# A change to a kernel

A Trainium2 kernel in raw Bass. Each change is traced through the code before it is run; then its result is given, and at the end why.

## The inputs

From the reference program:

~~~python
D_MODEL = 1024
BATCH = 1
SEQ = 1024
DEPTH = 1
HEAD_DIM = 64
DSA_HEADS = 8
IDX_HEADS = 8
IDX_DIM = 64
TOPK_MAX = 256
SWA_HEADS = 8
SWA_KV_HEADS = 2
WINDOW = 128
BLOCK = 128
MEM_TOKENS = 256
MEM_HEADS = 4
MEM_HEAD_DIM = D_MODEL // MEM_HEADS
D_MIX = (DSA_HEADS + SWA_HEADS) * HEAD_DIM
D_FF = 4 * D_MODEL
ROPE_THETA = 10000.0
LN_EPS = 1e-5
DEEPNORM_ALPHA = (2.0 * DEPTH) ** 0.25
DEEPNORM_BETA = (8.0 * DEPTH) ** -0.25
IN_SIZES = (DSA_HEADS * HEAD_DIM, HEAD_DIM, HEAD_DIM,
            IDX_HEADS * IDX_DIM, IDX_DIM, IDX_HEADS,
            SWA_HEADS * HEAD_DIM, SWA_KV_HEADS * HEAD_DIM, SWA_KV_HEADS * HEAD_DIM)
IN_COLS = sum(IN_SIZES)
kernel_name = "hymba_dsa_swa_sink_deepnorm_layer"
_drawn_inputs = setup_inputs
def setup_inputs(seed: int = 0) -> dict:
    key = jax.random.key(seed)
    ks = jax.random.split(key, 20)
    f32 = jnp.float32
    n = lambda k, shape, s: jax.random.normal(k, shape, f32) * s
    x = n(ks[0], (BATCH, SEQ, D_MODEL), 1.0)
    mem = n(ks[1], (BATCH, MEM_TOKENS, D_MODEL), 1.0)
    positions = jnp.broadcast_to(jnp.arange(SEQ, dtype=jnp.int32)[None, :], (BATCH, SEQ))
    return {
        "x": x,
        "mem": mem,
        "positions": positions,
        "w_in": n(ks[2], (DEPTH, D_MODEL, IN_COLS), D_MODEL ** -0.5),
        "b_in": n(ks[3], (DEPTH, IN_COLS), 0.01),
        "swa_sinks": n(ks[4], (DEPTH, SWA_HEADS), 0.5),
        "w_o": n(ks[5], (DEPTH, D_MIX, D_MODEL), D_MIX ** -0.5 * DEEPNORM_BETA),
        "ln1_g": 1.0 + n(ks[6], (DEPTH, D_MODEL), 0.02),
        "ln1_b": n(ks[7], (DEPTH, D_MODEL), 0.02),
        "wq_mem": n(ks[8], (DEPTH, D_MODEL, D_MODEL), D_MODEL ** -0.5),
        "wk_mem": n(ks[9], (DEPTH, D_MODEL, D_MODEL), D_MODEL ** -0.5),
        "wv_mem": n(ks[10], (DEPTH, D_MODEL, D_MODEL), D_MODEL ** -0.5),
        "wo_mem": n(ks[11], (DEPTH, D_MODEL, D_MODEL), D_MODEL ** -0.5 * DEEPNORM_BETA),
        "ln2_g": 1.0 + n(ks[12], (DEPTH, D_MODEL), 0.02),
        "ln2_b": n(ks[13], (DEPTH, D_MODEL), 0.02),
        "w_up": n(ks[14], (DEPTH, D_MODEL, D_FF), D_MODEL ** -0.5 * DEEPNORM_BETA),
        "w_down": n(ks[15], (DEPTH, D_FF, D_MODEL), D_FF ** -0.5 * DEEPNORM_BETA),
        "ln3_g": 1.0 + n(ks[16], (DEPTH, D_MODEL), 0.02),
        "ln3_b": n(ks[17], (DEPTH, D_MODEL), 0.02),
    }
def setup_inputs(seed=0):
    import zlib
    import numpy as np
    out = dict(_drawn_inputs(seed))
    spreads = {}
    factors = {'b_in': 8.0,
     'swa_sinks': 8.0,
     'ln1_g': 2.723,
     'ln1_b': 2.851,
     'ln2_g': 7.972,
     'ln2_b': 7.419,
     'ln3_g': 8.168,
     'ln3_b': 8.213}
    for name, (base, spread) in spreads.items():
        noise = np.random.default_rng([zlib.crc32(name.encode()), seed]).standard_normal(out[name].shape)
        drawn = base * np.exp(spread * noise) if base else spread * noise
        out[name] = __import__('jax').numpy.asarray(drawn.astype(out[name].dtype))
    for name, factor in factors.items():
        out[name] = (out[name] * factor).astype(out[name].dtype)
    return out
~~~

## The kernel

This version passes the check below. Parts that the changes do not touch are left out, as marked.

~~~python
import numpy as np
import concourse.bass as bass
from concourse import mybir
from concourse.alu_op_type import AluOpType as ALU
from contextlib import ExitStack
# ... lines 6 to 11 stand in the diff
SEQ = 1024
D = 1024
FF = 4096
HEAD = 64
HEADS = 8
MEM = 256
MEM_HEADS = 4
MEM_HEAD = D // MEM_HEADS
TOPK = 256
NT = SEQ // P
NK = D // P
HALF = 512
ALPHA = 2.0 ** 0.25
LN_EPS = 1e-5
SCALE = HEAD ** -0.5
# ... lines 27 to 33 stand in the diff
C_V, C_K, C_IQ, C_DQ, C_SQ = 0, 1, 2, 4, 6
C_MEM = 8
C_MIX = C_MEM + 4 * MEM_HEADS
C_G = C_MIX + 4
C_U = C_G + 4
C_MLP = C_U + 4
# ... lines 40 to 49 left out
    for j, what in enumerate(("dkik", "sk")):
        units += [(C_K, j, (what, 0), hf) for hf in range(2)]
    for chunk, what in ((C_IQ, "iq"), (C_DQ, "dq"), (C_SQ, "sq")):
# ... lines 53 to 55 left out
ROPE = rope_units()
N_ROPE_FIRST = 4 + 8
BIAS_COLUMN = {("dkik", 0): 0, ("sk", 0): 1}
# ... lines 59 to 62 left out
HEAD_ROW = {"keys": 0, "iq": 2 * P, "D": 6 * P, "S": 10 * P}
IDX = [(i, h) for i in range(FIRST_TOPK_TILE, NT) for h in range(HEADS)]
ATT = [("S", i, h) for i in range(NT) for h in range(HEADS)]
ATT += [("D", i, h) for i in range(NT) for h in range(HEADS)]
def keys_of(unit):
    kind, i, _ = unit
    if kind == "D":
        return 0, i + 1
    return (i - 1, 2) if i else (0, 1)
# ... lines 72 to 78 stand in the diff
L_DOWN = L_GEMM + 3 * 2 * NT
T_ROT = 0
T_ATT = []
_n = T_ROT + len(ROPE)
for _u in ATT:
    T_ATT.append(_n)
# ... lines 85 to 90 stand in the diff
        last[c] = ("A", A_ROPE + r)
    for h in range(MEM_HEADS):
        for what, use in enumerate((0, 1, 5, 9)):
            last[C_MEM + 4 * h + what] = ("A", A_MEM + 10 * h + use)
# ... lines 95 to 106 left out
def build_layer(nc, a):
    def place(name, shape, dtype, kb):
        return nc.alloc_sbuf_tensor_at(name, shape, dtype, offset=base + int(kb * 1024))
    base = (nc.sbuf_base + 63) // 64 * 64
    ctx = ExitStack()
    with ctx:
        def sem(name):
            return ctx.enter_context(nc.semaphore(name))
# ... lines 115 to 130 left out
        roped = [place(f"roped{s}", [P, HALF], F32, 156 + 2 * s) for s in range(2)]
        score, at = {}, 160.0
        for i in range(FIRST_TOPK_TILE, NT):
            score[i] = place(f"score{i}", [P, (i + 1) * P], F32, at)
# ... lines 135 to 141 stand in the diff
        b_v = place("b_v", [P, V_COLS], F32, 120)
        act_hi = place("act_hi", [P, NT, NK, P], F32R, 112)
        act_lo = place("act_lo", [P, NT, NK, P], F32R, 144)
        v_all = place("v_all", [P, NT, V_COLS], F32, 176.5)
# ... lines 146 to 149 left out
        prob = [place(f"prob{s}", [P, SEQ], F32, 183 + 4 * s) for s in range(2)]
        kv_hi = [place(f"kv_hi{s}", [P, 2, MEM], F32R, 191 + 4 * s) for s in range(2)]
        kv_lo = [place(f"kv_lo{s}", [P, 2, MEM], F32R, 193 + 4 * s) for s in range(2)]
        stage_out = [place(f"stage_out{s}", [P, HALF], F32, 199 + 2 * s) for s in range(2)]
# ... lines 154 to 162 stand in the diff
        x_res = [place(f"x_res{s}", [P, HALF], F32, 200.5 + 2 * s) for s in range(2)]
        p_work = [place(f"p_work{s}", [P, HALF], F32, 200.5 + 2 * s) for s in range(2)]
        hid_hi = [place(f"hid_hi{s}", [P, 2, HALF], F32R, 176.5 + 8 * s) for s in range(2)]
        hid_lo = [place(f"hid_lo{s}", [P, 2, HALF], F32R, 180.5 + 8 * s) for s in range(2)]
# ... lines 167 to 188 left out
        ring_l = [ctx.enter_context(nc.psum_tensor(f"ring_l{s}", [P, 2 * HALF], F32)) for s in range(2)]
        ring_t = [ctx.enter_context(nc.psum_tensor(f"ring_t{s}", [P, HALF], F32)) for s in range(2)]
        ring_a = [ctx.enter_context(nc.psum_tensor(f"ring_a{s}", [P, HALF], F32)) for s in range(2)]
        l_full, l_free = sems("l_full", 2), sems("l_free", 2)
        t_full, t_free = sems("t_full", 2), sems("t_free", 2)
        a_full, a_free = sems("a_full", 2), sems("a_free", 2)
        def freed(eng, sem2, n):
            if n >= 2:
                eng.wait_ge(sem2[n % 2], n // 2)
        def filled(eng, sem2, n):
            eng.wait_ge(sem2[n % 2], n // 2 + 1)
        def emptied(eng, sem2, n):
            eng.wait_ge(sem2[n % 2], n // 2 + 1)
        def chunk_used(eng, c):
            if c == C_V:
                eng.wait_ge(v_full, NT)
# ... lines 205 to 213 stand in the diff
                  ring_l[1][:, 0:HALF], ring_l[1][:, HALF:]]
        v_full = sem("v_full")
        v_done = sem("v_done")
        q_rounded = sem("q_rounded")
        q_split = sem("q_split")
        qk_stored = sems("qk_stored", 2)
        keys_in = sem("keys_in")
        q_in = sems("q_in", 3)
        consts_in = sem("consts_in")
        pos_in = sem("pos_in")
        mem_in = sem("mem_in")
        x_in = sems("x_in", NK)
        x_hi_done = sem("x_hi_done")
        x_lo_done = sem("x_lo_done")
        mem_hi_done = sem("mem_hi_done")
        mem_lo_done = sem("mem_lo_done")
        raw_in = sems("raw_in", 2)
        w_rounded = sem("w_rounded")
        w_ready = sem("w_ready")
        trig_steps = sem("trig_steps")
        trig_done = sem("trig_done")
        rope_done = sem("rope_done")
        relu_done = sem("relu_done")
        dve_step = sem("dve_step")
        kv_hi_done = sem("kv_hi_done")
        staged = sem("staged")
# ... lines 240 to 245 stand in the diff
        x_res_in = sems("x_res_in", 2)
        gb_in = sem("gb_in")
        bn_done = sem("bn_done")
        std_done = sem("std_done")
        ln_done = sem("ln_done")
        mem_bias_done = sem("mem_bias_done")
        mem_prob_done = sem("mem_prob_done")
        sq_done = sem("sq_done")
        hid_hi_done = sem("hid_hi_done")
        hid_ready = sem("hid_ready")
        out_done = sem("out_done")
        qk_dram = nc.dram_tensor("qk_dram", [2, 14 * P, SEQ], F32, kind="Internal").ap()
        g_dram = nc.dram_tensor("g_dram", [NK, P, D], F32, kind="Internal").ap()
        u_dram = nc.dram_tensor("u_dram", [NK, P, D], F32, kind="Internal").ap()
# ... lines 260 to 266 left out
        def source_of(c):
# ... lines 268 to 279 left out
            f, what = divmod(c - C_MLP, 2)
# ... lines 281 to 283 left out
        def _(sp):
            def load_gb(n):
                sp.dma_start(gamma[:], a["gamma"][n].partition_broadcast(P)).then_inc(gb_in, 16)
                sp.dma_start(beta[:], a["beta"][n].partition_broadcast(P)).then_inc(gb_in, 16)
            def load_queries(j):
                if j < NT - FIRST_TOPK_TILE:
                    row, i = HEAD_ROW["iq"], FIRST_TOPK_TILE + j
                    units = N_ROPE_FIRST
                else:
                    kind, i, _ = ATT[(j - (NT - FIRST_TOPK_TILE)) * HEADS]
                    row = HEAD_ROW[kind]
                    units = len(ROPE)
                for s in range(2):
                    sp.wait_ge(qk_stored[s], 32 * (units // 2))
                if j >= 3:
                    filled(sp, l_full, (j - 3) * HEADS + HEADS - 1)
                for part in range(2):
# ... lines 301 to 306 stand in the diff
                for j in range(4):
                    for part, key in enumerate((key_hi[j], key_lo[j])):
                        for half in range(2):
                            sp.dma_start(key[half * HEAD:(half + 1) * HEAD, :].bitcast(F32),
                                         qk_dram[part, j * HEAD:(j + 1) * HEAD, :]).then_inc(keys_in, 16)
            sp.dma_start(pos_i[:], a["positions"].partition_broadcast(P)).then_inc(pos_in, 16)
            sp.dma_start(inv_freq[:], a["inv_freq"]).then_inc(pos_in, 16)
            sp.dma_start(raw[0][:, 0:columns_of(0)], source_of(0)).then_inc(raw_in[0], 16)
            for k in range(NK):
                sp.dma_start(x_raw[k][:], a["x_t"][k]).then_inc(x_in[k], 16)
            sp.dma_start(b_v[:], a["bias_v"].partition_broadcast(P)).then_inc(consts_in, 16)
            sp.dma_start(sinks[:], a["sinks"].partition_broadcast(P)).then_inc(consts_in, 16)
# ... lines 319 to 342 stand in the diff
                    load_gb(1)
                if c == C_MLP + 2:
                    sp.wait_ge(ln_done, 2 * NT)
                    load_gb(2)
                sp.wait_ge(w_ready, c - 1)
                dst = raw[c % 2][:, 0:columns_of(c)]
                if C_G <= c < C_MLP:
                    dst = dst.rearrange("p (k n) -> p k n", k=4)
                sp.dma_start(dst, source_of(c)).then_inc(raw_in[c % 2], 16)
            for t in range(NT):
                sp.wait_ge(ln_done, 2 * NT + t + 1)
                sp.dma_start(a["out"][t], h_buf[:, t, :]).then_inc(out_done, 16)
            sp.wait_ge(out_done, 16 * NT)
        @block.gpsimd
        def _(pool):
            for c in range(N_CHUNKS):
                s, n = slot_of(c), columns_of(c)
                pool.wait_ge(raw_in[c % 2], 16 * (c // 2 + 1))
# ... lines 361 to 367 stand in the diff
                    .then_inc(w_rounded, 1)
                pool.wait_ge(w_rounded, c + 1)
                pool.tensor_tensor(w_lo[s][:, 0:n], raw[c % 2][:, 0:n], w_hi[s][:, 0:n].bitcast(F32),
                                   ALU.subtract).then_inc(w_ready, 1)
        @block.tensor
        def _(pe):
            def exact(dst, parts, first=True, final=True):
                for n, (lh, ll, rh, rl) in enumerate(parts):
                    pe.matmul(dst, lh, rh, start=(first and n == 0), stop=False)
                    pe.matmul(dst, lh, rl, start=False, stop=False)
                    last = pe.matmul(dst, ll, rh, start=False, stop=(final and n == len(parts) - 1))
                return last
            def parts_of(c, k):
                s, n = slot_of(c), columns_of(c)
                return [w[s][:, 0:n].rearrange("p (k n) -> p k n", k=k) for w in (w_hi, w_lo)]
            pe.wait_ge(w_ready, C_V + 1)
            wh, wl = parts_of(C_V, NK)
            for k in range(NK):
                pe.wait_ge(x_lo_done, k + 1)
                for t in range(NT):
                    tok = slice(t * P, (t + 1) * P)
                    mm = exact(v_bank[t][:, 0:V_COLS], [(x_hi[:, k, tok], x_lo[:, k, tok], wh[:, k, :], wl[:, k, :])],
# ... lines 390 to 419 left out
            def split_scores(dst, q, key, k0, width):
                for lo in range(0, width, HALF):
                    hi = min(lo + HALF, width)
                    pe.matmul(dst[:, lo:hi], q, key_hi[key][:, k0 + lo:k0 + hi], start=True, stop=False)
                    mm = pe.matmul(dst[:, lo:hi], q, key_lo[key][:, k0 + lo:k0 + hi], start=False, stop=True)
                return mm
            def index_scores(n):
                i, h = IDX[n]
                j = n // HEADS
                pe.wait_ge(keys_in, 16 * 16)
                pe.wait_ge(q_in[j % 3], 32 * (j // 3 + 1))
# ... lines 431 to 480 stand in the diff
                nk = keys_of(ATT[n])[1]
                pe.wait_ge(prob_done, n + 1)
                for g in range((nk + 3) // 4):
                    m = T_ATT[n] + g
                    freed(pe, t_free, m)
                    for j in range(4 * g, min(4 * g + 4, nk)):
                        mm = pe.transpose(ring_t[m % 2][:, (j % 4) * P:(j % 4 + 1) * P],
                                          prob[n % 2][:, j * P:(j + 1) * P], ident[:])
                    mm.then_inc(t_full[m % 2], 1)
# ... lines 490 to 506 stand in the diff
                    for j in range(4):
                        mm = pe.transpose(ring_t[(n + g) % 2][:, j * P:(j + 1) * P],
# ... lines 509 to 516 stand in the diff
                if stage == 1:
                    pe.wait_ge(mem_prob_done, NT + t + 1)
                    turn_tile(n, lambda k: p_store[:, t, k * P:(k + 1) * P] if k < 4
# ... lines 520 to 527 left out
            def product(g):
# ... lines 529 to 534 left out
                for kh in range(2):
                    wh, wl = parts_of(c + kh, 4)
                    mm = exact(ring_l[n % 2][:, 0:HALF],
# ... lines 538 to 541 left out
            def up(u):
# ... lines 543 to 548 left out
                for j in range(2):
                    n = A_UP + 2 * u + j
                    freed(pe, a_free, n)
                    col = slice(j * P, (j + 1) * P)
# ... lines 553 to 556 left out
            def down(u):
                f = u // 2
                wh, wl = parts_of(C_MLP + 2 * f + 1, 2)
                pe.wait_ge(w_ready, C_MLP + 2 * f + 2)
                pe.wait_ge(hid_ready, 2 * u + 2)
                for tt in range(4):
# ... lines 563 to 565 left out
                    for half in range(2):
                        col = slice(half * HALF, (half + 1) * HALF)
                        mm = exact(ring_l[n % 2][:, col],
                                   [(hid_hi[u % 2][:, j, tok], hid_lo[u % 2][:, j, tok],
                                     wh[:, j, col], wl[:, j, col]) for j in range(2)])
                    mm.then_inc(l_full[n % 2], 1)
            project_and_rotate(0, N_ROPE_FIRST)
# ... lines 573 to 581 stand in the diff
                if 0 <= n - 2 < len(ATT):
# ... lines 583 to 588 stand in the diff
                product(g)
                if g + 2 < NT:
                    turn_o(g + 2)
# ... lines 592 to 601 left out
        def _(act):
# ... lines 603 to 642 left out
            for n in range(len(IDX)):
                width = (IDX[n][0] + 1) * P
# ... lines 645 to 647 left out
            evacuate(N_ROPE_FIRST, len(ROPE))
            act.wait_ge(mem_in, 16)
            act.activation(mem_hi[:], mem_raw[:], ACT.Copy).then_inc(mem_hi_done, 1)
# ... lines 651 to 677 stand in the diff
                if n >= 2:
                    filled(act, t_full, T_ATT[n - 1] - 1)
                act.activation(prob[n % 2][:, 0:width], logit[n % 2][:, 0:width], ACT.Exp, scale=-1.0,
                               bias=neg_max[:, n:n + 1], accum_out=sums[:, n:n + 1]).then_inc(prob_done, 1)
            def move_probs(n):
                nk = keys_of(ATT[n])[1]
                if n >= 2:
                    multiplied(act, n - 2)
                for g in range((nk + 3) // 4):
                    m = T_ATT[n] + g
                    filled(act, t_full, m)
                    w = min(4, nk - 4 * g) * P
                    act.activation(prob_t[n % 2][:, g * HALF:g * HALF + w], ring_t[m % 2][:, 0:w],
                                   ACT.Copy).then_inc(t_free[m % 2], 1)
            def exp_sinks(tile):
# ... lines 693 to 698 stand in the diff
                    move_probs(n - 2)
                last = n - 3
                if last % HEADS == HEADS - 1 and 0 <= last and ATT[last][0] == "S":
                    exp_sinks(last // HEADS)
# ... lines 703 to 707 left out
            def load_x(g):
# ... lines 709 to 711 left out
                act.dma_start(x_res[g % 2][:], a["x"][t][:, ch * HALF:(ch + 1) * HALF])\
                    .then_inc(x_res_in[g % 2], 16)
            def root(n):
# ... lines 715 to 721 stand in the diff
            round_groups(T_O + 2, 1)
            for g in range(N_GEMM):
                stage, ch, t = g // (2 * NT), g // NT % 2, g % NT
                if stage == 1:
                    dst = p_store[:, t, :] if ch == 0 else p_work[t % 2][:]
# ... lines 727 to 730 left out
                    for hh in range(2):
                        col = slice(hh * MEM, (hh + 1) * MEM)
                        e = act.activation(dst[:, col], ring_l[n % 2][:, col], ACT.Exp, scale=MEM_SCALE,
                                           bias=mem_bias[g % 2][:, hh:hh + 1],
                                           accum_out=mem_sum[g % 2][:, hh:hh + 1])
# ... lines 736 to 772 left out
        def _(dve):
            steps = [0]
            def chain(ins):
                steps[0] += 1
                ins.then_inc(dve_step, 1)
                dve.wait_ge(dve_step, steps[0])
            def then(ins):
                steps[0] += 1
                ins.then_inc(dve_step, 1)
                return steps[0]
# ... lines 783 to 836 left out
            def index_sum(n):
                i, h = IDX[n]
                width = (i + 1) * P
                dve.wait_ge(relu_done, n + 1)
                src, w = ring_l[n % 2][:, 0:width], v_all[:, i, h:h + 1]
                if h == 0:
                    dve.wait_ge(v_done, NT)
                    dve.tensor_scalar(score[i][:], src, w, None, ALU.mult).then_inc(l_free[n % 2], 1)
                else:
                    emptied(dve, l_free, n - 1)
                    dve.scalar_tensor_tensor(out=score[i][:], in0=src, scalar=w, in1=score[i][:],
                                             op0=ALU.mult, op1=ALU.add).then_inc(l_free[n % 2], 1)
                if h == HEADS - 1:
                    emptied(dve, l_free, n)
                    chain(dve.tensor_scalar(score[i][:], score[i][:], IDX_SCALE, None, ALU.mult))
# ... lines 852 to 885 stand in the diff
            rotate_and_split(N_ROPE_FIRST, len(ROPE), 3.0)
# ... lines 887 to 899 stand in the diff
                    select_until(i)
                width = keys_of(ATT[n])[1] * P
                if kind == "S":
# ... lines 903 to 911 left out
                dve.tensor_tensor_reduce(logit[n % 2][:, 0:width], ring_l[m % 2][:, 0:width], mask,
                                         -SCALE, start, ALU.add, ALU.min, neg_max[:, n:n + 1])\
                    .then_inc(l_free[m % 2], 1)
# ... lines 915 to 940 stand in the diff
                last = n - 2
                if last >= 0 and last % HEADS == HEADS - 1 and last < NT * HEADS:
                    add_sinks(last // HEADS)
# ... lines 944 to 951 stand in the diff
                    dve.tensor_tensor(act_lo[:, t, 4 * g:4 * g + 4, :], ring_t[(n + g) % 2][:],
                                      act_hi[:, t, 4 * g:4 * g + 4, :].bitcast(F32), ALU.subtract)\
                        .then_inc(t_free[(n + g) % 2], 1)
            def moments(n, t):
                for half in range(2):
                    c = then(dve.bn_stats(bn[n % 2][:, half, :], h_buf[:, t, half * HALF:(half + 1) * HALF]))
                dve.wait_ge(dve_step, c)
                dve.bn_aggr(mean_var[n % 2][:], bn[n % 2][:]).then_inc(bn_done, 1)
            def norm(n, t):
# ... lines 961 to 963 left out
                c1 = then(dve.tensor_scalar(var_eps[:], mean_var[n % 2][:, 1:2], LN_EPS, None, ALU.add))
# ... lines 965 to 1125 left out
~~~

## The check

Each version is built for the chip and then run in the instruction-level simulator with its race detector on. The run must end, and the outputs must be finite and agree with the reference within bounds. A version can fail by a data race, a semaphore race, a deadlock, NaN or inf, wrong values, a read of memory that it has not written, or a refusal by the build. The simulator fills memory that was never written with NaN and refuses most reads of bytes that still belong to an earlier tile.

## Change 1, to the kernel above

~~~diff
--- before.py
+++ after.py
@@ -6,6 +6,8 @@
 F32 = mybir.dt.float32
 F32R = mybir.dt.float32r
 I32 = mybir.dt.int32
+U8 = mybir.dt.uint8
+U16 = mybir.dt.uint16
 ACT = mybir.ActivationFunctionType
 AX = mybir.AxisListType
 P = 128
@@ -27,7 +29,6 @@
 MEM_SCALE = MEM_HEAD ** -0.5
 IDX_SCALE = (HEAD ** -0.5) * (HEADS ** -0.5)
 MASKED = -1.0e30
-TAKEN = -3.0e38
 FIRST_TOPK_TILE = TOPK // P
 V_COLS = HEADS + HEAD + 2 * HEAD
 CHUNK = 2048
@@ -72,7 +73,7 @@
 A_ROPE = 0
 A_MEM = A_ROPE + len(ROPE)
 A_ATT = A_MEM + 10 * MEM_HEADS
-A_UP = A_ATT + 2 * NT
+A_UP = A_ATT + NT
 L_IDX = 0
 L_ATT = L_IDX + len(IDX)
 L_GEMM = L_ATT + len(ATT)
@@ -85,6 +86,13 @@
     _n += (keys_of(_u)[1] + 3) // 4
 T_O = _n
 T_STAGE = T_O + 2 * NT
+def mem_step(n):
+    first, count = 8, 10 * MEM_HEADS
+    spread = NT * HEADS - first
+    for use in range(count):
+        if first + use * spread // count == n:
+            return use
+    return None
 def last_uses():
     last = {}
     for r, (c, _, _, _) in enumerate(ROPE):
@@ -135,7 +143,7 @@
             at += (i + 1) * P * 4 / 1024
         x_raw = [place(f"x_raw{k}", [P, SEQ], F32, (128 if k < 4 else 160) + 4 * (k % 4))
                  for k in range(NK)]
-        mem_raw = place("mem_raw", [P, NK, MEM], F32, 48)
+        mem_raw = place("mem_raw", [P, NK, MEM], F32, 72)
         pos_i = place("pos_i", [P, SEQ], I32, 144)
         angle = place("angle", [P, SEQ], F32, 112)
         turns = place("turns", [P, SEQ], F32, 116)
@@ -154,9 +162,21 @@
         q_hi = [place(f"q_hi{s}", [P, HALF], F32R, 199 + 2 * s) for s in range(2)]
         neg_max = place("neg_max", [P, len(ATT)], F32, 203)
         sums = place("sums", [P, len(ATT)], F32, 203.5)
-        m8 = [place(f"m8_{s}", [P, 8], F32, 204 + s / 16) for s in range(2)]
-        sink_exp = place("sink_exp", [P, HEADS], F32, 204.125)
-        inv_sum = place("inv_sum", [P, HEADS], F32, 204.1875)
+        sink_exp = place("sink_exp", [P, HEADS], F32, 204)
+        inv_sum = place("inv_sum", [P, HEADS], F32, 204.03125)
+        N_SEL = NT - FIRST_TOPK_TILE
+        count = place("count", [P, N_SEL], F32, 204.0625)
+        minus_rank = place("minus_rank", [P, N_SEL], F32, 204.09375)
+        sign = place("sign", [P, N_SEL], F32, 204.125)
+        trial = place("trial", [P, N_SEL], I32, 204.15625)
+        trial_next = place("trial_next", [P, N_SEL], I32, 204.1875)
+        refused = place("refused", [P, N_SEL], I32, 204.21875)
+        negative = place("negative", [P, N_SEL], F32, 204.25)
+        threshold = place("threshold", [P, N_SEL], F32, 204.28125)
+        ties = place("ties", [P, N_SEL], F32, 204.3125)
+        unread = [[place(f"unread{e}_{s}", [P, SEQ], U8, (197, 156)[e] + s) for s in range(2)] for e in range(2)]
+        is_tie = unread[1][0]
+        tie_rank = place("tie_rank", [P, SEQ], U16, 158)
         p_store = place("p_store", [P, NT, HALF], F32, 176.5)
         gamma = place("gamma", [P, D], F32, 192.5)
         beta = place("beta", [P, D], F32, 196.5)
@@ -205,9 +225,20 @@
                 return
             ring, n = LAST_USE[c]
             filled(eng, a_full if ring == "A" else l_full, n)
+        swa_out = [ring_l[s][:, HALF:] for s in range(2)]
+        def attended(eng, tile):
+            if tile < NT:
+                eng.wait_ge(swa_full, tile + 1)
+            else:
+                filled(eng, a_full, A_ATT + tile - NT)
+        def normalised(eng, tile):
+            if tile < NT:
+                eng.wait_ge(swa_free, tile + 1)
+            else:
+                emptied(eng, a_free, A_ATT + tile - NT)
         def multiplied(eng, n):
             if n % HEADS == HEADS - 1:
-                filled(eng, a_full, A_ATT + n // HEADS)
+                attended(eng, n // HEADS)
             else:
                 eng.wait_ge(pv_done, n // HEADS * (HEADS - 1) + n % HEADS + 1)
         v_bank = [ring_a[0], ring_a[1], ring_t[0], ring_t[1], ring_l[0][:, 0:HALF], ring_l[0][:, HALF:],
@@ -240,6 +271,8 @@
         stored = sems("stored", 2)
         prob_done = sem("prob_done")
         pv_done = sem("pv_done")
+        swa_full = sem("swa_full")
+        swa_free = sem("swa_free")
         sink_sum = sem("sink_sum")
         sink_done = sem("sink_done")
         hi_done = sem("hi_done")
@@ -301,6 +334,9 @@
                     sp.dma_start(q_tile[j % 3][part * HEAD:(part + 1) * HEAD, :, :].bitcast(F32),
                                  qk_dram[part, row:row + HEADS * HEAD, i * P:(i + 1) * P]
                                  .rearrange("(h d) t -> d h t", d=HEAD)).then_inc(q_in[j % 3], 16)
+            def mem_unit(c):
+                use = 10 * ((c - C_MEM) // 4) + (0, 1, 5, 9)[(c - C_MEM) % 4]
+                return next(n for n in range(NT * HEADS) if mem_step(n) == use)
             def load_keys():
                 for s in range(2):
                     sp.wait_ge(qk_stored[s], 32 * 2)
@@ -319,24 +355,27 @@
             for name, tile in CONSTS:
                 sp.dma_start(tile[:], a[name]).then_inc(consts_in, 16)
             sp.dma_start(raw[1][:], source_of(1)).then_inc(raw_in[1], 16)
+            att_loaded = 3
             for c in range(2, N_CHUNKS):
                 if c == C_SQ:
                     load_keys()
                     for j in range(NT - FIRST_TOPK_TILE):
                         load_queries(j)
-                if c == C_MEM:
+                if c == C_MEM + 2:
                     chunk_used(sp, C_MEM - 1)
                     sp.dma_start(mem_raw[:], a["mem_t"]).then_inc(mem_in, 16)
                     for j in range(3):
                         load_queries(NT - FIRST_TOPK_TILE + j)
-                if c == C_MIX + 2:
-                    for j in range(3, 2 * NT):
-                        load_queries(NT - FIRST_TOPK_TILE + j)
+                if C_MEM + 2 < c <= C_MIX + 2:
+                    ahead = 2 * NT if c == C_MIX + 2 else 3 + (mem_unit(c - 3) - 1) // HEADS
+                    while att_loaded < ahead:
+                        load_queries(NT - FIRST_TOPK_TILE + att_loaded)
+                        att_loaded += 1
                 if c == C_MIX + 2:
                     chunk_used(sp, C_MIX - 1)
                     for s in range(2):
                         sp.wait_ge(stored[s], 16 * 4 * MEM_HEADS)
-                    filled(sp, a_full, A_ATT + 2 * NT - 1)
+                    attended(sp, 2 * NT - 1)
                     load_gb(0)
                 if c == C_U + 1:
                     sp.wait_ge(ln_done, NT)
@@ -361,7 +400,7 @@
                 if 2 <= c < C_MIX + 2:
                     chunk_used(pool, c - 2)
                 elif C_MIX + 2 <= c < C_MIX + 4:
-                    filled(pool, a_full, A_ATT + 2 * NT - 1)
+                    attended(pool, 2 * NT - 1)
                 elif c >= C_MIX + 4:
                     chunk_used(pool, c - 4)
                 pool.tensor_scalar(w_hi[s][:, 0:n], raw[c % 2][:, 0:n], 1.0, 1.0, ALU.mult, ALU.mult)\
@@ -431,50 +470,49 @@
                 freed(pe, l_free, L_IDX + n)
                 split_scores(ring_l[n % 2], q_tile[j % 3][:, h, :], 1, 0, (i + 1) * P)\
                     .then_inc(l_full[n % 2], 1)
-            def memory_head(h):
+            def memory_product(use):
+                h, what = divmod(use, 10)
                 n = A_MEM + 10 * h
-                for kv in range(2):
-                    pe.wait_ge(w_ready, C_MEM + 4 * h + kv + 1)
-                    freed(pe, a_free, n + kv)
-                    wh, wl = parts_of(C_MEM + 4 * h + kv, NK)
+                m = n + what
+                if use == 0:
+                    pe.wait_ge(mem_lo_done, 1)
+                pe.wait_ge(w_ready, C_MEM + 4 * h + (what if what < 2 else 2 + (what - 2) // 4) + 1)
+                freed(pe, a_free, m)
+                dst = ring_a[m % 2]
+                if what < 2:
+                    wh, wl = parts_of(C_MEM + 4 * h + what, NK)
                     for j in range(2):
                         col = slice(j * P, (j + 1) * P)
-                        mm = exact(ring_a[(n + kv) % 2][:, j * MEM:(j + 1) * MEM],
+                        mm = exact(dst[:, j * MEM:(j + 1) * MEM],
                                    [(wh[:, k, col], wl[:, k, col], mem_hi[:, k, :], mem_lo[:, k, :])
                                     for k in range(NK)])
-                    mm.then_inc(a_full[(n + kv) % 2], 1)
-                for use in range(4):
-                    m = n + 2 + use
-                    pe.wait_ge(w_ready, C_MEM + 4 * h + 3)
+                elif what < 6:
                     emptied(pe, a_free, n)
-                    freed(pe, a_free, m)
                     wh, wl = parts_of(C_MEM + 4 * h + 2, 2)
                     for j in range(2):
-                        col = slice((2 * use + j) * P, (2 * use + j + 1) * P)
-                        mm = exact(ring_a[m % 2][:, j * MEM:(j + 1) * MEM],
+                        col = slice((2 * (what - 2) + j) * P, (2 * (what - 2) + j + 1) * P)
+                        mm = exact(dst[:, j * MEM:(j + 1) * MEM],
                                    [(wh[:, k, col], wl[:, k, col], kv_hi[0][:, k, :], kv_lo[0][:, k, :])
                                     for k in range(2)])
-                    mm.then_inc(a_full[m % 2], 1)
-                for use in range(4):
-                    m = n + 6 + use
-                    mt, half = divmod(use, 2)
-                    pe.wait_ge(w_ready, C_MEM + 4 * h + 4)
+                else:
                     emptied(pe, a_free, n + 1)
-                    freed(pe, a_free, m)
                     wh, wl = parts_of(C_MEM + 4 * h + 3, 2)
+                    mt, half = divmod(what - 6, 2)
                     row = slice(mt * P, (mt + 1) * P)
                     col = slice(half * HALF, (half + 1) * HALF)
-                    exact(ring_a[m % 2][:], [(kv_hi[1][:, k, row], kv_lo[1][:, k, row],
-                                              wh[:, k, col], wl[:, k, col]) for k in range(2)])\
-                        .then_inc(a_full[m % 2], 1)
+                    mm = exact(dst[:], [(kv_hi[1][:, k, row], kv_lo[1][:, k, row], wh[:, k, col], wl[:, k, col])
+                                        for k in range(2)])
+                mm.then_inc(a_full[m % 2], 1)
             def scores(n):
                 kind, i, h = ATT[n]
                 k0, nk = keys_of(ATT[n])
                 key = 0 if kind == "D" else 2 + h // (HEADS // 2)
                 j = NT - FIRST_TOPK_TILE + n // HEADS
                 pe.wait_ge(q_in[j % 3], 32 * (j // 3 + 1))
-                freed(pe, l_free, L_ATT + n)
                 m = L_ATT + n
+                freed(pe, l_free, m)
+                if nk * P > HALF:
+                    normalised(pe, NT - 1)
                 split_scores(ring_l[m % 2], q_tile[j % 3][:, h, :], key, k0 * P, nk * P)\
                     .then_inc(l_full[m % 2], 1)
             def turn_probs(n):
@@ -490,17 +528,23 @@
             def times_values(n):
                 kind, i, h = ATT[n]
                 k0, nk = keys_of(ATT[n])
-                m = A_ATT + n // HEADS
-                if h == 0:
-                    freed(pe, a_free, m)
+                if kind == "S":
+                    dst, done = swa_out[i % 2], swa_full
+                    if h == 0 and i >= 2:
+                        normalised(pe, i - 2)
+                else:
+                    m = A_ATT + i
+                    dst, done = ring_a[m % 2], a_full[m % 2]
+                    if h == 0:
+                        freed(pe, a_free, m)
                 for g in range((nk + 3) // 4):
                     emptied(pe, t_free, T_ATT[n] + g)
                 v0 = HEADS if kind == "D" else HEADS + HEAD + HEAD * (h // (HEADS // 2))
                 for j in range(nk):
-                    mm = pe.matmul(ring_a[m % 2][:, h * HEAD:(h + 1) * HEAD],
+                    mm = pe.matmul(dst[:, h * HEAD:(h + 1) * HEAD],
                                    prob_t[n % 2][:, j * P:(j + 1) * P],
                                    v_all[:, k0 + j, v0:v0 + HEAD], start=(j == 0), stop=(j == nk - 1))
-                mm.then_inc(a_full[m % 2] if h == HEADS - 1 else pv_done, 1)
+                mm.then_inc(done if h == HEADS - 1 else pv_done, 1)
             def turn_tile(n, block_of):
                 for g in range(2):
                     freed(pe, t_free, n + g)
@@ -509,8 +553,8 @@
                                           block_of(4 * g + j), ident[:])
                     mm.then_inc(t_full[(n + g) % 2], 1)
             def turn_o(t):
-                emptied(pe, a_free, A_ATT + t)
-                emptied(pe, a_free, A_ATT + NT + t)
+                normalised(pe, t)
+                normalised(pe, NT + t)
                 turn_tile(T_O + 2 * t, lambda k: h_buf[:, t, k * P:(k + 1) * P])
             def turn_result(stage, t):
                 n = T_STAGE + 2 * (stage * NT + t)
@@ -573,9 +617,6 @@
             for n in range(len(IDX)):
                 index_scores(n)
             project_and_rotate(N_ROPE_FIRST, len(ROPE))
-            pe.wait_ge(mem_lo_done, 1)
-            for h in range(MEM_HEADS):
-                memory_head(h)
             for n in range(len(ATT) + 3):
                 if n < len(ATT):
                     scores(n)
@@ -583,6 +624,8 @@
                     turn_probs(n - 2)
                 if 0 <= n - 3 < len(ATT):
                     times_values(n - 3)
+                if mem_step(n) is not None:
+                    memory_product(mem_step(n))
             turn_o(0)
             turn_o(1)
             for g in range(N_GEMM):
@@ -651,27 +694,29 @@
             act.wait_ge(rope_done, len(ROPE))
             for s in range(2):
                 act.wait_ge(qk_stored[s], 16 * len(ROPE))
-            for h in range(MEM_HEADS):
-                n = A_MEM + 10 * h
-                for kv in range(2):
-                    filled(act, a_full, n + kv)
-                    act.activation(kv_hi[kv][:], ring_a[(n + kv) % 2][:], ACT.Copy).then_inc(kv_hi_done, 1)
-                for use in range(8):
-                    m = n + 2 + use
-                    e = 8 * h + use
-                    filled(act, a_full, m)
-                    if e >= 2:
-                        act.wait_ge(stored[e % 2], 16 * (e // 2))
-                    act.activation(stage_out[e % 2][:], ring_a[m % 2][:], ACT.Copy).then_inc(a_free[m % 2], 1)
-                    emptied(act, a_free, m)
-                    if use < 4:
-                        dst = g_dram[2 * use:2 * use + 2, :, h * MEM:(h + 1) * MEM].rearrange("k p n -> p k n")
-                        src = stage_out[e % 2][:].rearrange("p (k n) -> p k n", k=2)
-                    else:
-                        mt, half = divmod(use - 4, 2)
-                        dst = u_dram[2 * h + mt, :, half * HALF:(half + 1) * HALF]
-                        src = stage_out[e % 2][:]
-                    act.dma_start(dst, src).then_inc(stored[e % 2], 16)
+            def move_memory(use):
+                h, what = divmod(use, 10)
+                m = A_MEM + use
+                filled(act, a_full, m)
+                if what < 2:
+                    if h:
+                        filled(act, a_full, m - 10 + 4)
+                    act.activation(kv_hi[what][:], ring_a[m % 2][:], ACT.Copy).then_inc(kv_hi_done, 1)
+                    return
+                e = 8 * h + what - 2
+                if e >= 2:
+                    act.wait_ge(stored[e % 2], 16 * (e // 2))
+                act.activation(stage_out[e % 2][:], ring_a[m % 2][:], ACT.Copy).then_inc(a_free[m % 2], 1)
+                emptied(act, a_free, m)
+                if what < 6:
+                    k = 2 * (what - 2)
+                    dst = g_dram[k:k + 2, :, h * MEM:(h + 1) * MEM].rearrange("k p n -> p k n")
+                    src = stage_out[e % 2][:].rearrange("p (k n) -> p k n", k=2)
+                else:
+                    mt, half = divmod(what - 6, 2)
+                    dst = u_dram[2 * h + mt, :, half * HALF:(half + 1) * HALF]
+                    src = stage_out[e % 2][:]
+                act.dma_start(dst, src).then_inc(stored[e % 2], 16)
             def exp_unit(n):
                 width = keys_of(ATT[n])[1] * P
                 emptied(act, l_free, L_ATT + n)
@@ -693,6 +738,8 @@
                 act.wait_ge(sink_sum, tile + 1)
                 act.activation(sink_exp[:], sink_exp[:], ACT.Exp).then_inc(sink_done, 1)
             for n in range(len(ATT) + 2):
+                if mem_step(n - 1) is not None:
+                    move_memory(mem_step(n - 1))
                 if 0 <= n - 1 < len(ATT):
                     exp_unit(n - 1)
                 if 0 <= n - 2:
@@ -715,7 +762,7 @@
                 act.wait_ge(bn_done, n + 1)
                 act.activation(std[n % 2][:], mean_var[n % 2][:, 1:2], ACT.Sqrt, bias=eps[:])\
                     .then_inc(std_done, 1)
-            emptied(act, a_free, A_ATT + 2 * NT - 1)
+            normalised(act, 2 * NT - 1)
             load_x(0)
             load_x(1)
             round_groups(T_O, 0)
@@ -852,34 +899,111 @@
                     own = slice(i * P, width)
                     chain(dve.tensor_tensor(score[i][:, own], score[i][:, own], causal[:, P:2 * P], ALU.add))
             def select_keys():
-                for pair in ((2, 3), (4, 5), (6, 7)):
-                    cost = sum(2 * (0.07 + (i + 1) * P / 960.0) for i in pair)
-                    taken = [0, 0]
-                    for _ in range(TOPK // 8):
-                        top = [0, 0]
-                        for s, i in enumerate(pair):
-                            dve.wait_ge(dve_step, max(taken[s], 1))
-                            top[s] = then(dve.max(m8[s][:], score[i][:]))
-                        for s, i in enumerate(pair):
-                            dve.wait_ge(dve_step, top[s])
-                            taken[s] = then(dve.match_replace(score[i][:], m8[s][:], score[i][:], TAKEN))
-                        yield cost, None
-                    for s, i in enumerate(pair):
-                        dve.wait_ge(dve_step, taken[s])
-                        chain(dve.tensor_scalar(score[i][:], score[i][:], TAKEN / 2, MASKED,
-                                                ALU.is_gt, ALU.mult))
-                        yield 0.6, i
+                groups = [(0, 4), (4, N_SEL)]
+                written = []
+                def tally(c, compare, limit, start):
+                    if len(written) >= 2:
+                        dve.wait_ge(dve_step, written[-2])
+                    i = FIRST_TOPK_TILE + c
+                    width = (i + 1) * P
+                    dst = unread[place_now[0]][len(written) % 2][:, 0:width]
+                    written.append(then(dve.tensor_scalar(dst, score[i][:], limit, start, compare, ALU.add,
+                                                          accum_out=count[:, c:c + 1])))
+                    return 0.19 + width / 937.0
+                for c in range(N_SEL):
+                    yield tally(c, ALU.is_ge, 0.0, None), None
+                dve.wait_ge(dve_step, written[-1])
+                chain(dve.tensor_scalar(negative[:], count[:], float(TOPK), None, ALU.is_lt))
+                last = then(dve.tensor_scalar(sign[:], negative[:], -2.0, 1.0, ALU.mult, ALU.add))
+                for c in range(N_SEL):
+                    width = (FIRST_TOPK_TILE + c + 1) * P
+                    ranked = then(dve.tensor_scalar(minus_rank[:, c:c + 1], negative[:, c:c + 1],
+                                                    float(2 * TOPK - 1 - width), -float(TOPK),
+                                                    ALU.mult, ALU.add))
+                dve.wait_ge(dve_step, last)
+                for c in range(N_SEL):
+                    i = FIRST_TOPK_TILE + c
+                    last = then(dve.tensor_scalar(score[i][:], score[i][:], sign[:, c:c + 1], None, ALU.mult))
+                    yield 0.06 + (i + 1) * P / 1700.0, None
+                dve.wait_ge(dve_step, last)
+                top = 30
+                c1 = then(dve.memset(trial[:], 1 << top))
+                dve.memset(trial_next[:], 3 << (top - 1)).then_inc(dve_step, 1)
+                steps[0] += 1
+                dve.wait_ge(dve_step, steps[0])
+                small = []
+                def take_back(g, k):
+                    lo, hi = groups[g]
+                    counted = written[-1]
+                    def find():
+                        dve.wait_ge(dve_step, counted)
+                        found[g] = then(dve.tensor_scalar(refused[:, lo:hi], count[:, lo:hi], 0.0,
+                                                          float(1 << k), ALU.is_lt, ALU.mult))
+                    def apply():
+                        dve.wait_ge(dve_step, found[g])
+                        src = trial_next if k else trial
+                        ready[g] = then(dve.tensor_tensor(trial[:, lo:hi], refused[:, lo:hi], src[:, lo:hi],
+                                                          ALU.bitwise_xor))
+                    def prepare():
+                        if k >= 2:
+                            dve.wait_ge(dve_step, ready[g])
+                            then(dve.tensor_scalar(trial_next[:, lo:hi], trial[:, lo:hi], 1 << (k - 2), None,
+                                                   ALU.bitwise_xor))
+                    return [find, apply, prepare]
+                found, ready = [0, 0], [steps[0], steps[0]]
+                for k in range(top, -1, -1):
+                    for g, (lo, hi) in enumerate(groups):
+                        dve.wait_ge(dve_step, ready[g])
+                        for n, c in enumerate(range(lo, hi)):
+                            cost = tally(c, ALU.is_ge, trial[:, c:c + 1].bitcast(F32), minus_rank[:, c:c + 1])
+                            yield cost, None
+                            if small:
+                                small.pop(0)()
+                            if n == hi - lo - 1:
+                                for step in small:
+                                    step()
+                        small = take_back(g, k)
+                for step in small:
+                    step()
+                dve.wait_ge(dve_step, steps[0])
+                chain(dve.tensor_tensor(threshold[:], sign[:], trial[:].bitcast(F32), ALU.mult))
+                for c in range(N_SEL):
+                    i = FIRST_TOPK_TILE + c
+                    width = (i + 1) * P
+                    col = slice(c, c + 1)
+                    limit, rank, tie = threshold[:, col], tie_rank[:, 0:width], is_tie[:, 0:width]
+                    chain(dve.tensor_scalar(score[i][:], score[i][:], sign[:, col], None, ALU.mult))
+                    yield width / 1700.0, None
+                    cost = tally(c, ALU.is_gt, limit, None)
+                    dve.wait_ge(dve_step, written[-1])
+                    chain(dve.tensor_scalar(ties[:, col], count[:, col], -1.0, float(TOPK), ALU.mult, ALU.add))
+                    yield cost + 0.3, None
+                    chain(dve.tensor_scalar(tie, score[i][:], limit, None, ALU.is_equal))
+                    yield width / 1700.0, None
+                    chain(dve.tensor_tensor_scan(rank, tie, tie, 0.0, ALU.add, ALU.bypass))
+                    yield width / 900.0, None
+                    chain(dve.scalar_tensor_tensor(out=tie, in0=rank, scalar=ties[:, col], in1=tie,
+                                                   op0=ALU.is_gt, op1=ALU.mult))
+                    yield width / 900.0, None
+                    chain(dve.scalar_tensor_tensor(out=score[i][:], in0=score[i][:], scalar=limit, in1=tie,
+                                                   op0=ALU.is_lt, op1=ALU.max))
+                    yield width / 900.0, None
+                    chain(dve.tensor_scalar(score[i][:], score[i][:], MASKED, None, ALU.mult))
+                    yield width / 1700.0, i
+            place_now = [0]
             selection = select_keys()
             selected = set(range(FIRST_TOPK_TILE))
             def select_for(us):
-                while us > 0:
+                while us > 0 and len(selected) < NT:
                     cost, tile = next(selection, (1e9, None))
                     us -= cost
                     if tile is not None:
                         selected.add(tile)
             def select_until(i):
                 while i not in selected:
-                    selected.add(next(selection)[1])
+                    tile = next(selection)[1]
+                    if tile is not None:
+                        selected.add(tile)
             rotate_and_split(0, N_ROPE_FIRST, 0)
             for n in range(len(IDX)):
                 index_sum(n)
@@ -887,13 +1011,17 @@
             dve.wait_ge(mem_hi_done, 1)
             dve.tensor_tensor(mem_lo[:], mem_raw[:], mem_hi[:].bitcast(F32), ALU.subtract)\
                 .then_inc(mem_lo_done, 1)
-            for h in range(MEM_HEADS):
-                for kv in range(2):
-                    n = A_MEM + 10 * h + kv
+            for s in range(2):
+                dve.wait_ge(qk_stored[s], 16 * len(ROPE))
+            dve.wait_ge(dve_step, steps[0])
+            place_now[0] = 1
+            def split_memory(use):
+                h, kv = divmod(use, 10)
+                if kv < 2:
+                    m = A_MEM + use
                     dve.wait_ge(kv_hi_done, 2 * h + kv + 1)
-                    dve.tensor_tensor(kv_lo[kv][:], ring_a[n % 2][:], kv_hi[kv][:].bitcast(F32),
-                                      ALU.subtract).then_inc(a_free[n % 2], 1)
-                    select_for(3 if kv == 0 else 20)
+                    dve.tensor_tensor(kv_lo[kv][:], ring_a[m % 2][:], kv_hi[kv][:].bitcast(F32),
+                                      ALU.subtract).then_inc(a_free[m % 2], 1)
             def mask_logits(n):
                 kind, i, h = ATT[n]
                 if kind == "D":
@@ -915,26 +1043,30 @@
             def add_sinks(tile):
                 emptied(dve, l_free, L_ATT + tile * HEADS + HEADS - 1)
                 if tile:
-                    emptied(dve, a_free, A_ATT + tile - 1)
+                    normalised(dve, tile - 1)
                 dve.tensor_tensor(sink_exp[:], neg_max[:, tile * HEADS:(tile + 1) * HEADS], sinks[:],
                                   ALU.add).then_inc(sink_sum, 1)
             def normalise(tile):
-                m = A_ATT + tile
+                if tile < NT:
+                    src, free = swa_out[tile % 2], swa_free
+                else:
+                    m = A_ATT + tile - NT
+                    src, free = ring_a[m % 2][:], a_free[m % 2]
                 total = sums[:, tile * HEADS:(tile + 1) * HEADS]
                 dve.wait_ge(prob_done, (tile + 1) * HEADS)
                 if tile:
-                    emptied(dve, a_free, m - 1)
+                    normalised(dve, tile - 1)
                 if tile < NT:
                     dve.wait_ge(sink_done, tile + 1)
                     chain(dve.tensor_tensor(total, total, sink_exp[:], ALU.add))
                 chain(dve.reciprocal(inv_sum[:], total))
-                filled(dve, a_full, m)
+                attended(dve, tile)
                 col = HEADS * HEAD if tile < NT else 0
                 dve.tensor_tensor(h_buf[:, tile % NT, col:col + HEADS * HEAD]
                                   .rearrange("p (h d) -> p h d", h=HEADS),
-                                  ring_a[m % 2][:].rearrange("p (h d) -> p h d", h=HEADS),
+                                  src.rearrange("p (h d) -> p h d", h=HEADS),
                                   inv_sum[:].rearrange("p (h o) -> p h o", o=1)
-                                  .to_broadcast([P, HEADS, HEAD]), ALU.mult).then_inc(a_free[m % 2], 1)
+                                  .to_broadcast([P, HEADS, HEAD]), ALU.mult).then_inc(free, 1)
             for n in range(len(ATT) + 4):
                 if n < len(ATT):
                     mask_logits(n)
@@ -944,8 +1076,12 @@
                 last = n - 4
                 if last >= 0 and last % HEADS == HEADS - 1:
                     normalise(last // HEADS)
+                if mem_step(n - 1) is not None:
+                    split_memory(mem_step(n - 1))
                 if n < NT * HEADS:
-                    select_for(1.0)
+                    select_for(2.2)
+                else:
+                    select_for(1.2)
             def low_groups(n, t, count):
                 for g in range(2):
                     dve.wait_ge(hi_done, count + g + 1)
~~~

### Trace

1. The hunks, in order.
   - Adds dtypes U8 and U16, and drops `TAKEN`.
   - `A_UP = A_ATT + NT`: the a-ring keeps only the eight D tiles.
   - `mem_step` spreads 40 memory products over attention iterations.
   - `mem_raw` moves from 48 to 72 KiB.
   - `m8` goes. Small selection tiles take 204 to 204.34 KiB, `unread` takes 197 and 156, `tie_rank` takes 158.
   - `swa_out` is the upper half of each `ring_l`, with `swa_full` and `swa_free`.
   - SP delays `mem_raw` and meters the query loads.
   - PE, ACT and DVE interleave memory work with attention.
   - The max8 selection becomes a bitwise threshold search with tie ranks.

2. `mem_step`: first 8, spread 56, count 40, so use u sits at n = 8 + 56u//40. Uses 0, 1, 2, 3 give 8, 9, 10, 12, and use 39 gives 62. The spacing is 1.4, so no two uses share an n. All 40 are met before 64, so the `next(...)` in `mem_unit` always finds one.

3. Can SP, Pool and PE lock?
   - At c=10 SP waits for chunk 7's last use, a rope product, which needs no memory data.
   - At c=12, `mem_unit(9)` is 9 and `ahead` is 4. Query tile 3 waits for l_full of unit 55, which is attention unit 7, before product use 1 at n=9.
   - In general the queries loaded at c wait for scores up to `mem_unit(c-3)-2`. A memory chunk c's first product comes after the last use of c-1.
   - Pool's chunk c waits for the last use of c-2, also earlier.
   - At c=24, `mem_unit(21)` is 51 and `ahead` is 9. At c=25 it is 57 and 10. At c=26 everything is loaded.
   - Memory ends at n=62, which needs query tile 7 only. No cycle appears.

4. PE, ACT and DVE around one product.
   - Use 0 at PE n=8 is moved at ACT n=9 and split at DVE n=9. `kv_lo` then increments `a_free`.
   - Use 2 at PE n=10 needs that slot and `emptied(pe, a_free, n)`. DVE n=9 needs nothing of PE later than scores(9), already issued.
   - ACT n=10 first waits for use 1 at PE n=9. That iteration's `turn_probs(7)` needs exp_unit(7), done at ACT n=8.
   - The sink chain for tile 0 is add_sinks at DVE n=9, exp_sinks at ACT n=10, normalise at DVE n=11. It waits on nothing later. `swa_full` for tile 0 comes at PE n=10, before that iteration's memory product. The order is acyclic.

5. Is `kv_hi` overwritten while PE still reads it? `filled(act, a_full, m - 10 + 4)` names what=4 for kv 0, though what=5 also reads it. ACT has, however, already waited for a_full of every earlier use in its own `move_memory` calls, through use 10h-1. `kv_lo` follows through `kv_hi_done`. The named wait is redundant, so the reads have ended.

6. PSUM: `ring_l` is 1024 fp32, two banks, and `swa_out` is the second.
   - S scores are at most 256 wide and stay in the first bank. DVE reads of logits and PE writes of S outputs therefore use different banks, as the Trainium skill requires of two engines that access the same partitions at the same time.
   - Index scores also used the second bank. scores(0) and scores(1) wait for l_free of the last two index units before times_values(0), so DVE's last reads are done.
   - Tile i≥2 waits for `swa_free` i-1. D tiles i≥4 wait for `normalised(pe, NT - 1)` before writing past 512.
   - Each head's group has finished before the next `start=True` in the bank, so cleared bits harm nothing.
   - For a_full and a_free, D tile 0 is A_ATT+0 directly after 40 memory products, and A_UP follows after eight. The counts stay contiguous.

7. SBUF overlays.
   - `unread[0]` at 197–199 is `kv_lo[1]`'s place. DVE waits for all its steps before `place_now[0] = 1`, and `kv_lo` comes later.
   - `unread[1]` and `tie_rank` at 156–160 are `roped`. The DVE waits `qk_stored[s]` for 16*len(ROPE) before using them. Scores begin at 160.
   - `is_tie` appears only at the end of the search. 31 passes at about 5.6 µs exceed what the rope phase spends at 3 per unit, so it falls after the switch.
   - Six fp32 are 24 bytes in 32-byte places, ending near 204.31, inside the 200.5–204.5 later used by `x_res`.
   - The tenants at 72–80 while `mem_raw` is live, and the places of mem_hi, prob_t and logit, are left out.

8. The search by hand.
   - Count of score≥0 below 256 flips the row's sign. `minus_rank` is then -256 + 511 - width = -(width-255), the correct rank from the other side.
   - trial starts at 1<<30 and trial_next at 3<<29. `find` gives 2^30 where refused, and `apply` xors it with trial_next, clearing bit 30 and trying bit 29. `prepare` adds bit 28.
   - At k=1 no prepare runs, and at k=0 the source is trial itself. All bits are settled.
   - Could a trial be NaN? Flipped masked keys reach 1e30, whose bits lie below 0x7F000000, so the exponent never becomes all ones.

9. Queueing of `small`. Group 0's three steps run in group 1's two tallies: one, one, then the last in the closing loop. Group 1's three run in the next group 0's first three tallies.
   - Each tally group waits `ready[g]`, `find` waits the last count, and `apply` waits `found[g]`. The next apply's found is later than prepare's increment.
   - `dst` waits written[-2]. The Trainium skill warns that the DVE drain does not make a read after a write safe, and each dependence here has such a wait.

10. Operands. The xor is over int32, raw bits. Both pointer scalars of a tally are fp32, so they have the same dtype, as the skill requires of two in one instruction. `accum_out` is fp32, and the U8 output holds 0 or 1 if scalar2 seeds the accumulator rather than each element. The printed lines do not state that meaning. The Trainium skill does not say how this builder takes `start` of None.

11. Ties. ties = 256 - count above. The scan ranks equal keys in index order, and rank > ties drops the rest. `(score < limit) max drop`, times MASKED, yields -1e30 for rejected keys and zero for kept ones. Every final step is chained, and the second sign multiplication restores scores exactly.

12. Forecast: no fault follows from the printed lines. The riskiest access is the S output in the upper `ring_l` bank, closed by the l_free waits and `normalised(pe, NT - 1)`. What remains is the seeded accumulator's meaning and the unprinted tenants at 72 KiB. A pass is expected.

Verdict before the run: it passes the check (chance of passing: 73 in 100).

### Result

The version passed the check.

## Why change 1 passed

A near version deadlocked:

~~~text
DeadlockException: Deadlock detected!
simulate(): machine quiescent with 10 timeline(s) still parked — deadlock:
  Core 0: DVE waits for PE, PE waits for DVE.
  Core 0: DVE is stuck at I-13725 (EventSemaphore, just before kernel.py:1041): l_full0 (Sem100) is 56 and must be >= 57. PE I-3635 (Matmult, kernel.py:464) would add 1, but comes 1 instruction after I-3634, where PE is stuck; 119 more instructions would add to it.
  Core 0: PE is stuck at I-3634 (Matmult, kernel.py:463): swa_free (Sem153) is 7 and must be >= 8. DVE I-13747 (TensorTensor, kernel.py:1066) would add 1, but comes 18 instructions after I-13725, where DVE is stuck.
[cut]
~~~

From that version to this one:

~~~diff
--- before.py
+++ after.py
@@ -336,6 +336,4 @@
                                  .rearrange("(h d) t -> d h t", d=HEAD)).then_inc(q_in[j % 3], 16)
             def mem_unit(c):
-                if c >= C_MIX:
-                    return 2 * NT * HEADS
                 use = 10 * ((c - C_MEM) // 4) + (0, 1, 5, 9)[(c - C_MEM) % 4]
                 return next(n for n in range(NT * HEADS) if mem_step(n) == use)
@@ -369,6 +367,7 @@
                     for j in range(3):
                         load_queries(NT - FIRST_TOPK_TILE + j)
-                if c > C_MEM + 2:
-                    while att_loaded < min(2 * NT, 3 + (mem_unit(c - 3) - 1) // HEADS):
+                if C_MEM + 2 < c <= C_MIX + 2:
+                    ahead = 2 * NT if c == C_MIX + 2 else 3 + (mem_unit(c - 3) - 1) // HEADS
+                    while att_loaded < ahead:
                         load_queries(NT - FIRST_TOPK_TILE + att_loaded)
                         att_loaded += 1
@@ -513,5 +512,5 @@
                 m = L_ATT + n
                 freed(pe, l_free, m)
-                if kind == "D":
+                if nk * P > HALF:
                     normalised(pe, NT - 1)
                 split_scores(ring_l[m % 2], q_tile[j % 3][:, h, :], key, k0 * P, nk * P)\
~~~

The easiest place to break is the new wait before D scores, because `swa_out` shares the upper half of `ring_l` with scores wider than `HALF`. PE must wait for `normalised(pe, NT - 1)`, that is `swa_free` at 8, but DVE supplies it only in `normalise(7)` at n=67 (`last = n - 4` is 63). Before that DVE runs `mask_logits(64)` to `mask_logits(67)`, each needing its own scores.

The line `if nk * P > HALF:` delays the wait to `nk` of 5, D tile 4, unit 96. PE has by then issued scores 64 to 67 without the wait, and `times_values(63)` at n=66 has raised `swa_full` to 8. DVE can reach n=67. D tiles 0 to 3 are at most 512 wide and stay out of the shared bank.

The near version had `if kind == "D":`, so unit 64 waited. Its message shows that pair: DVE wants `l_full0` at 57 and has 56 (unit 48 + 64 = 112, and 112 // 2 + 1 = 57). PE's I-3634 wants `swa_free` at 8 and has 7, and I-13747 would add it, 18 instructions after I-13725, where DVE is stuck. The rule is from the code: a wait must not precede, on its engine, work that its signaller needs first.

On a chip. No chip run of this version is shown, and a pass in the simulator leaves that open.

The trace in hindsight. The forecast was right. Step 6 came nearest to deciding it: it found the shared bank and limited the wait to D tiles from 4 on. It closed the overwrite, yet never counted whether that wait can be met; step 4 traced DVE and PE only around the memory products. The missing count is unit 96 against `normalise(7)` at n=67.

Step 7 is false in "ending near 204.31": `ties` starts at 204.3125 and its 24 bytes end near 204.34, still below 204.5. The other numbers recount correctly.

Step 10 left open the meaning of `start` and of its None form; the pass supports the assumed meaning in the simulator. Steps 7 and 12 rested on unprinted tenants at 72 KiB, and the pass found no conflict there.

To carry over. When a result buffer moves into the unused half of a ring buffer and a producer gains a wait for its release, find the first loop trip that executes the wait and check that the releasing engine can get there without that producer's later output.
